# A change to a kernel

A Trainium2 kernel in raw Bass. Each change is traced through the code before it is run; then its result is given, and at the end why.

## The inputs

From the reference program:

~~~python
D_MODEL = 1024
BATCH = 1
SEQ = 256
DEPTH = 1
HEAD_DIM = 64
N_HEADS_FOX = 8
N_HEADS_MOBA = 8
FOX_WIDTH = N_HEADS_FOX * HEAD_DIM
MOBA_WIDTH = N_HEADS_MOBA * HEAD_DIM
MIX_WIDTH = FOX_WIDTH + MOBA_WIDTH
IN_WIDTH = 3 * FOX_WIDTH + 3 * MOBA_WIDTH + N_HEADS_FOX
Q_BLOCK = 128
MOBA_BLOCK = 256
MOBA_TOPK = 3
MOBA_Q_CHUNK = 64
NUM_BUCKETS = 32
MAX_DISTANCE = 128
N_EXPERTS = 32
TOP_K = 4
D_EXPERT = D_MODEL
SWIGLU_LIMIT = 7.0
SWIGLU_ALPHA = 1.702
EXPERT_ROW_BLOCK = 128
RMS_EPS = 1e-6
D_FF = 2816
F_GROUPS = 4
F_GROUP_CH = 128
F_WIDTH = F_GROUPS * F_GROUP_CH
DA_HEADS = 4
DA_HEAD_DIM = 64
DA_V_DIM = 2 * DA_HEAD_DIM
QK_WIDTH = DA_HEADS * 2 * DA_HEAD_DIM
V_WIDTH = DA_HEADS * DA_V_DIM
GATE_WIDTH = 2 * D_MODEL
IN_WIDTH_2 = F_WIDTH + 2 * QK_WIDTH + V_WIDTH + GATE_WIDTH
REL_BUCKETS = 32
REL_MAX_DIST = 128
NORM_EPS = 1e-6
SUBLN_EPS = 1e-5
_drawn_inputs = setup_inputs
def setup_inputs(seed=0):
    out = dict(first_inputs(seed))
    for name, value in second_inputs(seed + 1).items():
        if name != "x":
            out[name + "_2"] = value
    return out
def setup_inputs(seed=0):
    import zlib
    import numpy as np
    out = dict(_drawn_inputs(seed))
    spreads = {}
    factors = {'g_post_ffn': 3.39,
     'b_router': 2.841,
     'b_gate_up': 8.0,
     'b_down': 8.0,
     'ffn1_norm_2': 6.884,
     'mix_norm_2': 4.402,
     'lambda_q2_2': 37.52,
     'lambda_k2_2': 200.0,
     'subln_g_2': 179.325,
     'ffn2_norm_2': 29.562,
     'final_norm_2': 22.516,
     'rel_bias_2': 7.101,
     'lambda_k1_2': 4.118}
    for name, (base, spread) in spreads.items():
        noise = np.random.default_rng([zlib.crc32(name.encode()), seed]).standard_normal(out[name].shape)
        drawn = base * np.exp(spread * noise) if base else spread * noise
        out[name] = jnp.asarray(drawn.astype(out[name].dtype))
    for name, factor in factors.items():
        out[name] = (out[name] * factor).astype(out[name].dtype)
    return out
~~~

## The kernel

This version passes the check below. Parts that the changes do not touch are left out, as marked.

~~~python
import math
from contextlib import ExitStack
import concourse.bass as bass
import numpy as np
from concourse import mybir
F32 = mybir.dt.float32
F32R = mybir.dt.float32r
I32 = mybir.dt.int32
U32 = mybir.dt.uint32
ALU = mybir.AluOpType
ACT = mybir.ActivationFunctionType
AX = mybir.AxisListType.X
P = 128
T = 256
TT = T // P
D = 1024
KT = D // P
HALF = 512
DH = 64
NHEAD = 16
NE = 32
TOPK = 4
CH = 32
NCH = T // CH
INL = 3
QUARTERS = P // CH
QC = D // QUARTERS
# ... lines 28 to 33 left out
SLOTS = 4
# ... lines 35 to 39 left out
C_ID, C_FLIP, C_MASK, C_TRI, C_OH, C_IOTA, C_END = 0, 128, 256, 384, 896, 1152, 1280
R_C, R_GPM, R_GPF, R_F1, R_MN, R_F2, R_ADA, R_SUB, R_END = 0, 8, 16, 24, 32, 40, 48, 96, 97
# ... lines 42 to 48 left out
    for tt in range(TT):
# ... lines 50 to 62 left out
def two_blocks(nc, a, const1, const2, out):
    with ExitStack() as ctx:
        def sb(name, cols, parts=P, dt=F32):
# ... lines 66 to 68 left out
        def part(name, address, off, cols):
            return nc.alloc_sbuf_tensor_at(name, [P, cols], F32R, offset=address + 4 * off)
        sems = {}
        def sem(name):
            if name not in sems:
                sems[name] = ctx.enter_context(nc.semaphore(name))
            return sems[name]
        PS = ctx.enter_context(nc.psum_tensor("PS", [P, 8, HALF], F32))
        ring = sb("ring", SLOTS * SLAB)
        ring_at = last_address(SLOTS * SLAB)
        X = sb("X", TT * D)[:, :].rearrange("p (t d) -> p t d", t=TT)
        XNf = sb("XN", TT * D)
        xn_at = last_address(TT * D)
        XN = XNf[:, :].rearrange("p (t d) -> p t d", t=TT)
        HTf = sb("HT", KT * T)
        ht_at = last_address(KT * T)
        HT = HTf[:, :].rearrange("p (k t) -> p k t", k=KT)
        ARENA_COLS = 16512
        arena = sb("arena", ARENA_COLS)
        arena_at = last_address(ARENA_COLS)
        K1 = sb("ident", P)
        IOTA = sb("iota", P)
        ONES = sb("ones", P)
        VALS = sb("vals", 32 * 4)
        VC = sb("veccols", 104)
        AB = sb("adacols", 32)
# ... lines 95 to 100 stand in the diff
            assert off + n <= ARENA_COLS
            v = arena[0:parts, off:off + n]
            if len(shape) == 2:
                v = v.rearrange("p (a b) -> p a b", a=shape[0])
            elif len(shape) == 3:
                v = v.rearrange("p (a b c) -> p a b c", a=shape[0], b=shape[1])
            return v
        ident = K1[:, :]
        ones = ONES[:, :]
        BIAS2 = area(0, 4, TT, T)
        GGF = area(2048, D)
        GGM = area(3072, D)
        SCORE_BANK = (0, 1, 5)
# ... lines 114 to 119 left out
        TRI = area(11776, TT, T)
# ... lines 121 to 137 stand in the diff
        SGT = [[area(13272 + QC * (INL * b + c), T) for c in range(INL)] for b in range(2)]
        YS = [area(14808 + HALF * c, HALF) for c in range(INL)]
# ... lines 140 to 150 left out
        BKM = area(11776, TT * T)
# ... lines 152 to 158 stand in the diff
        MK = area(5760, TT, NE)
# ... lines 160 to 169 stand in the diff
        HTH = part("ht_high", ht_at, 0, KT * T)[:, :].rearrange("p (k t) -> p k t", k=KT)
        HTL = part("ht_low", arena_at, 2048, KT * T)[:, :].rearrange("p (k t) -> p k t", k=KT)
        HTH1 = part("ht_high_1", xn_at, 0, KT * T)[:, :].rearrange("p (k t) -> p k t", k=KT)
# ... lines 173 to 193 left out
        ADA, WIN, WOUT, MOE0 = [0, 1, 5, 6, 7, 8], [2, 3, 4], 9, 10
# ... lines 195 to 213 left out
        def slab_view(g):
            s = slot_of[g]
            return ring[:, s * SLAB:(s + 1) * SLAB].rearrange("p (k n) -> p k n", k=KT)
# ... lines 217 to 219 left out
        for part, g in enumerate(ADA):
# ... lines 221 to 237 left out
        pieces = []
        def piece(slab, kind, k0, n0):
            pieces.append((slab, kind, k0, n0))
            return len(pieces) - 1
# ... lines 242 to 248 left out
        def unit(kind, slab, n0, eng, op, dst, tt=0, gate_tile=None, gate=0, guard=0):
# ... lines 250 to 269 left out
        m0 = mark()
# ... lines 271 to 275 left out
        v_units(WIN[2], HALF, V[1])
# ... lines 277 to 282 stand in the diff
            for j in range(3):
# ... lines 284 to 299 left out
        PIECESV = len(pieces)
# ... lines 301 to 306 left out
        PIECES1 = wo_done = len(pieces)
        ffn_units(FF2)
        m4 = mark()
        down_done = [dp[2][-1] + 1 for dp in down_pieces]
# ... lines 311 to 317 stand in the diff
        expert_mm = [sem("first_half_mm"), sem("gate_up_mm"), sem("expert_down_mm")]
        slot_full = [sem(f"slot{s}_full") for s in range(SLOTS)]
# ... lines 320 to 331 left out
        def slab_wait(eng, g):
            eng.wait_ge(slot_full[slot_of[g]], full_count[g])
# ... lines 334 to 349 left out
        def load_count(eng, e):
            return eng.value_load(CNT[0:1, bass.ds(e + 1, 1)], min_val=0, max_val=T)
        def crowded(eng):
# ... lines 353 to 359 stand in the diff
            o = CH * (c % (GR // CH))
            return IOTA[:, o:o + CH]
        def spot(c):
            return places(c).rearrange("p (o j) -> p o j", o=1).to_broadcast([P, QUARTERS, CH])
        def total(tt, h):
            return PS[:, 4 + 2 * tt + h, :]
# ... lines 366 to 370 left out
        def _(sp):
# ... lines 372 to 376 left out
            def expert_slab(g):
                if (g - MOE0) % 3 == 2:
                    return slab_view(g)
                return gate_up_view(g).rearrange("p k u n -> p k (u n)")
# ... lines 381 to 387 stand in the diff
                    if MOE0 <= prev < FF1:
                        m = prev - MOE0
                        sp.wait_ge(expert_mm[m % 3], done(m // 3))
                    else:
                        sp.wait_ge(*release[prev])
                m = g - MOE0
                src = expert_source(m, m // 3) if MOE0 <= g < FF1 else sources[g]
                dst = expert_slab(g) if MOE0 <= g < FF1 else slab_view(g)[:, 0:src.shape[1], 0:src.shape[2]]
                sp.dma_start(dst, src).then_inc(slot_full[slot_of[g]], 16)
# ... lines 397 to 424 stand in the diff
                    sp.wait_ge(expert_mm[j % 3], i * (4 * INL) + done(j // 3))
                    g = MOE0 + SLOTS + j
# ... lines 427 to 440 left out
                    sp.wait_ge(sem("piece_mm"), down_done[0])
# ... lines 442 to 446 left out
            for tt in range(TT):
                sp.wait_ge(sem("result_ready"), tt + 1)
                sp.dma_start(out[0, tt * P:(tt + 1) * P, :], XN[:, tt, :]).then_inc(sem("stored"), 16)
            sp.wait_ge(sem("stored"), 16 * TT)
        @block.gpsimd
        def _(pool):
# ... lines 453 to 486 stand in the diff
                ins.then_inc(sem("pool_step"), 1)
                pool.wait_ge(sem("pool_step"), step[0])
            pool.wait_ge(sem("pos_parts"), 1)
# ... lines 490 to 506 stand in the diff
        @block.scalar
# ... lines 508 to 513 stand in the diff
                return nc.scalar.activation(out_, in_, func, **kw)
# ... lines 515 to 520 left out
            def split_until(p):
                while split[0] <= p:
                    q = split[0]
                    if q == 0 or pieces[q][0] != pieces[q - 1][0]:
                        slab_wait(act, pieces[q][0])
                    if q >= 4:
                        act.wait_ge(sem("piece_mm"), q - 3)
                    w, high, _ = piece_views(q)
                    f(high, w).then_inc(sem("split_high"), 1)
                    split[0] += 1
            def copy_units(u0, u1):
                for u in units[u0:u1]:
                    split_until(min(u["pieces"][-1] + 3, last_piece(u)))
                    if u["op"] == "mul":
                        act.wait_ge(sem("unit_D"), u["ordinal"])
                        f(HH[:, u["dst"] % FT, :], u["gate_tile"]).then_inc(sem("hid_high"), 1)
                    if u["eng"] != "A":
                        continue
                    src = PS[:, u["i"] % 4, 0:(T if u["kind"] == "T" else HALF)]
                    act.wait_ge(*u["ready"])
                    if u["guard"]:
                        act.wait_ge(sem("hid_low"), u["guard"])
                    if u["op"] == "scale":
                        ins = nc.scalar.mul(u["dst"], src, DH ** -0.5)
                    else:
                        ins = f(u["dst"], src, {"copy": ACT.Copy, "silu": ACT.Silu, "sigmoid": ACT.Sigmoid}[u["op"]])
                    ins.then_inc(sem("unit_A"), 1)
# ... lines 548 to 554 left out
                    act.wait_ge(sem("x_ver"), TT * (k - 1) + tt + 1)
# ... lines 556 to 560 left out
            def norm_columns(k, scale, bias):
# ... lines 562 to 573 left out
                        act.wait_ge(sem("ada_cols"), 2 * (k + 1))
# ... lines 575 to 579 left out
                if k == 0:
                    for half in range(2):
                        act.wait_ge(sem("ht_A"), 2 * half + 2)
                        act.wait_ge(sem("ht_D"), 2 * half + 2)
                        ks = slice(half * KT // 2, (half + 1) * KT // 2)
                        f(HTH1[:, ks, :], HT[:, ks, :]).then_inc(sem("ht1_high"), 1)
# ... lines 586 to 592 stand in the diff
# ... lines 593 to 598 left out
                norm_columns(n, scale, bias)
# ... lines 600 to 611 stand in the diff
                    if t >= 3:
                        act.wait_ge(sem("att_turned"), t - 2)
                    if t == 2:
                        act.wait_ge(sem("trow_out"), 16)
                    b, bank = t % 3, SCORE_BANK[t % 3]
# ... lines 617 to 620 left out
                if t >= 2:
                    h = t - 2
                    act.wait_ge(sem("att_turned"), h + 1)
# ... lines 624 to 631 stand in the diff
                  accum_out=RT[:, tt, 25:26])
                f(RT[:, tt, 32:64], LG[:, tt, :], ACT.Exp, bias=RT[:, tt, 24:25]).then_inc(sem("router_exp"), 1)
# ... lines 634 to 639 stand in the diff
                act.sem_inc(sem(s), 1)
# ... lines 641 to 724 left out
        def _(pe):
# ... lines 726 to 738 left out
                pe.wait_ge(sem("split_low"), p + 1)
                for tt in range(TT):
                    ins = tok_rows(p, tt, parts, kt0, bank_of(tt), first, last)
                ins.then_inc(sem("piece_mm"), 1)
            def sum_rows(todo, parts, last_kt):
                for p, kt0, h in todo[:-4]:
                    tok_piece(p, parts, kt0, lambda tt: 4 + 2 * tt + h, kt0 == 0, kt0 == last_kt)
                for tt in range(TT):
                    for p, kt0, h in todo[-4:]:
                        if tt == 0:
                            pe.wait_ge(sem("split_low"), p + 1)
                        ins = tok_rows(p, tt, parts, kt0, 4 + 2 * tt + h, kt0 == 0, kt0 == last_kt)
                        if tt == 1:
                            ins.then_inc(sem("piece_mm"), 1)
                    if tt == 0:
                        ins.then_inc(sem("first_rows_mm"), 1)
# ... lines 755 to 762 left out
                        pe.wait_ge(sem("split_low"), p + 1)
# ... lines 764 to 769 left out
                        ins.then_inc(sem("piece_mm"), 1)
# ... lines 771 to 783 left out
            def norm(k):
                turn_norm(k)
                if k >= 2:
# ... lines 787 to 827 stand in the diff
            pe.wait_ge(sem("oh_in"), 32)
            mm(PS[0:8, 5, 0:T], RB1, OH, start=True, stop=True).then_inc(sem("trow_mm"), 1)
            pe.wait_ge(sem("cond"), 1)
            pe.wait_ge(sem("ones"), 1)
            turn_norm(0)
            for part in range(2):
# ... lines 834 to 847 stand in the diff
                ins = mm(PS[0:8, 7, 0:T], FEX[:, 1, tt * 8:tt * 8 + 8], TRI[:, tt, :], start=tt == 0, stop=tt == 1)
            ins.then_inc(sem("cum_mm"), 1)
            unit_products(FORGET_SUM, m1[0], (HTH1, HTL))
            pe.wait_ge(sem("cum"), 1)
# ... lines 852 to 859 stand in the diff
# ... lines 860 to 864 left out
                    for qt in range(TT):
                        keys = P * (qt + 1)
                        bank = PS[:, b, P * qt:P * qt + keys]
# ... lines 868 to 873 left out
                    ins.then_inc(sem("att_mm"), 1)
                for fn, *arg in extra.get(t, []):
                    fn(*arg)
# ... lines 877 to 884 stand in the diff
                    mm(y[:, P:T], V[kind][:, 0, col:col + DH], pt[:, P:2 * P], start=True, stop=False)
                    mm(y[:, P:T], V[kind][:, 1, col:col + DH], pt[:, 2 * P:3 * P], start=False,
                       stop=True).then_inc(sem("att_mixed"), 1)
                if 2 <= t < NHEAD + 2:
                    h = t - 2
                    pe.wait_ge(sem("att_norm"), h + 1)
                    if h >= 2:
                        pe.wait_ge(sem("att_turned_sb"), h - 1)
# ... lines 893 to 908 stand in the diff
                        ins = nc.tensor.transpose(PS[:, 2 * tt + h, k * P:(k + 1) * P], HT[:, 4 * h + k, tt * P:(tt + 1) * P], ident)
# ... lines 910 to 915 left out
            mm(PS[0:1, 5, 2 * NE:3 * NE], ones[:, 0:1], MK[:, 1, :], start=False, stop=True).then_inc(sem("rank_mm"), 1)
            for tt in range(TT):
# ... lines 918 to 924 stand in the diff
# ... lines 925 to 985 left out
            def combine(b):
                def body(n, c):
                    for tt in range(TT):
                        for h in range(2):
                            r = slice(2 * CH * h, 2 * CH * (h + 1))
                            ins = mm(total(tt, h), SGT[b][c % INL][r, tt * P:(tt + 1) * P], YS[c % INL][r, :],
# ... lines 992 to 1009 stand in the diff
# ... lines 1010 to 1146 left out
        def _(dve):
            v = nc.vector
            step = [0]
            def link(ins):
                step[0] += 1
                ins.then_inc(sem("dve_step"), 1)
                dve.wait_ge(sem("dve_step"), step[0])
# ... lines 1154 to 1156 left out
            def split_until(p):
                while split[0] <= p:
                    q = split[0]
                    dve.wait_ge(sem("split_high"), q + 1)
                    if q >= 4:
                        dve.wait_ge(sem("piece_mm"), q - 3)
                    w, high, low = piece_views(q)
                    v.tensor_tensor(low, w, high, ALU.subtract).then_inc(sem("split_low"), 1)
                    split[0] += 1
# ... lines 1166 to 1190 left out
                        ins = v.tensor_scalar(u["dst"], src, DH ** -0.5, None, ALU.mult)
                    else:
                        ins = v.tensor_copy(u["dst"], src)
# ... lines 1194 to 1216 left out
                    dve.wait_ge(sem("ada_cols"), 2 * (k + 1))
# ... lines 1218 to 1236 left out
                        v.tensor_tensor(HTL[:, ks, :], HT[:, ks, :], HTH1[:, ks, :], ALU.subtract).then_inc(sem("ht1_low"), 1)
# ... lines 1238 to 1248 left out
                v.tensor_tensor(X[:, tt, :], X[:, tt, :], XN[:, tt, :], ALU.add).then_inc(sem("x_ver"), 1)
            def add_result(weight, n, whole, count):
                def add(tt):
                    if tt == 0 and n is not None:
                        dve.wait_ge(sem("first_rows_mm"), n)
                    else:
                        dve.wait_ge(sem(whole), count)
                    for h in range(2):
                        xs = X[:, tt, h * HALF:(h + 1) * HALF]
# ... lines 1258 to 1268 stand in the diff
                n = {0: 1, 1: 2, 3: 3, 4: 4}[part]
                if n > 1:
                    dve.wait_ge(sem("ada_cols"), n - 1)
                v.transpose(TURNED, PS[:, 6, 0:QC]).then_inc(sem("ada_row"), 1)
                dve.wait_ge(sem("ada_row"), part + 1)
                bias = VC[:, R_ADA + 8 * part:R_ADA + 8 * part + 8]
                dst = AB[:, 8 * (n - 1):8 * n]
                ins = v.tensor_tensor(dst, TURNED.rearrange("p (j r) -> p j r", r=CH)[:, :, 0], bias, ALU.add)
                if part in (1, 4):
                    link(ins)
# ... lines 1279 to 1291 stand in the diff
            dve.sem_inc(sem("trow_ready"), 1)
# ... lines 1293 to 1298 left out
            dve.wait_ge(sem("f_mm"), 1)
# ... lines 1300 to 1304 left out
            v.tensor_tensor(FEX[:, 1, :], FEX[:, 1, :], FEX[:, 0, :], ALU.subtract).then_inc(sem("forget_log"), 1)
            copy_units(FORGET, FORGET_SUM)
            dve.wait_ge(sem("cum_mm"), 1)
# ... lines 1308 to 1315 stand in the diff
                    m = ST[:, 16 + 2 * b:18 + 2 * b]
                    dve.wait_ge(sem("att_mm"), t + 1)
# ... lines 1318 to 1323 left out
                if 1 <= t <= NHEAD:
# ... lines 1325 to 1328 left out
                    link(v.reciprocal(r, ST[:, 22 + 2 * b:24 + 2 * b]))
# ... lines 1330 to 1349 stand in the diff
                link(v.tensor_copy(r[:, 8:16], IXU[:, tt, :]))
# ... lines 1351 to 1420 left out
# ... lines 1421 to 1433 stand in the diff
                for q in range(DVE_TURN):
# ... lines 1435 to 1445 left out
                    dve.wait_ge(sem("buckets_ready"), 1)
# ... lines 1447 to 1454 left out
            with crowded(dve):
                to_spare(dve, ("gate_min", "up_clip", "gated", "product", "hid", "sel_gates"))
                with dve.Fori(0, NE) as e:
                    for c in range(INL, NCH):
# ... lines 1459 to 1464 left out
# ... lines 1465 to 1470 stand in the diff
            norm_columns(2, VC[:, R_F1:R_F1 + 8], None)
# ... lines 1472 to 1560 left out
~~~

## The check

Each version is built for the chip and then run in the instruction-level simulator with its race detector on. The run must end, and the outputs must be finite and agree with the reference within bounds. A version can fail by a data race, a semaphore race, a deadlock, NaN or inf, wrong values, a read of memory that it has not written, or a refusal by the build. The simulator fills memory that was never written with NaN and refuses most reads of bytes that still belong to an earlier tile. The race detector takes semaphore waits and drains, with what follows from them, as order. Queue order serves between TensorE's matmuls and transposes, except in the row-tile case below; on another engine it does not order a compute instruction's write after an earlier compute instruction's read, whatever the distance. It also counts as data races, when nothing orders them, two engines on one PSUM bank and 32-partition quadrant, reads included; two matmuls from different row tiles of one tiling mode into one bank and quadrant; and two Pool instructions in which different Q7 cores both read or both write the same 16 partitions, the cores being counted from each operand's start partition. A wait on an engine's compute instruction covers its earlier compute instructions. Most reads of SBUF or PSUM bytes last written under another tensor's name are refused, padding included.

## Change 1, to the kernel above

~~~diff
--- before.py
+++ after.py
@@ -95,6 +95,7 @@
         ST = sb("stats", 96)
         COND = sb("cond", 8)
         CNT = ctx.enter_context(nc.sbuf_tensor("counts", [1, NE + 3], I32))
+        gate_dram = nc.dram_tensor("gate_rows", (2, D), F32, kind="Internal").ap()
         toeplitz_dram = nc.dram_tensor("toeplitz_rows", (8, 384), F32, kind="Internal").ap()
         def area(off, *shape, parts=P):
             n = int(np.prod(shape))
@@ -121,17 +122,19 @@
         TROW = area(12288, 384, parts=8)
         MASK = area(12672, P)
         FLIP = area(12800, P)
-        WF = area(12928, KT, 8)
+        WF = area(15320, KT, CH)
+        FPART = area(15576, T)
+        BCOL = area(16384, 1)
+        FOUR_ID = area(16352, CH)
         NCUM = area(12992, T)
-        BROW = area(13248, 8, parts=1)
-        TURNED = HTf[:, 0:QC]
-        GB = HTf[:, D:D + 2 * QC].rearrange("p (a b) -> p a b", a=2)
+        TURNED = area(15576, QC)
+        GB = [area(o, 2, QC) for o in (15840, 10496)]
         OH = area(4096, T, parts=NE)
         RB1 = area(4352, 8, parts=NE)
         VROWS = area(4480, P, parts=R_END)
         BK = area(12752, TT, T)
         FEX = area(10240, 3, 16)
-        MIXT = area(13272, KT, T)
+        MIXH = part("mix_high", arena_at, 13272, KT * T)[:, :].rearrange("p (k t) -> p k t", k=KT)
         GA = [area(3072 + QC * c, QC) for c in range(INL)]
         HID = [area(3840 + QC * c, KT, CH) for c in range(INL)]
         SG = [[area(13272 + QC * (INL * b + c), TT, P) for c in range(INL)] for b in range(2)]
@@ -152,7 +155,8 @@
         ESEL = [part(f"expert_rows_{j}", arena_at, 8960 + P * j, P)[:, :].rearrange("p (t i) -> p t i", t=QUARTERS)
                 for j in range(2)]
         WR = area(5120, KT, NE)
-        BRR = area(5376, NE, parts=1)
+        BRR = area(5376, NE)
+        RPART = area(9728, T)
         BDN = area(4096, D)
         GTT = area(5440, T)
         LG = area(5696, TT, NE)
@@ -160,10 +164,9 @@
         RT = area(5824, TT, 64)
         IXU = area(5952, TT, 8).bitcast(U32)
         NP = T + TT
-        POS_RAW, POS_HI, POS_LO = (arena[:, 260 * j:260 * j + NP].bitcast(I32) for j in range(3))
-        POS_HF, POS_LF = (arena[:, 780 + 260 * j:780 + 260 * j + NP] for j in range(2))
-        REL = area(1300, TT, T)
-        RTMP = area(0, TT, T)
+        POS_RAW, POS_HI, POS_LO = (XNf[:, 260 * j:260 * j + NP].bitcast(I32) for j in range(3))
+        POS_HF, POS_LF = (XNf[:, 780 + 260 * j:780 + 260 * j + NP] for j in range(2))
+        REL, RTMP, BKX = (XNf[:, o:o + TT * T].rearrange("p (a b) -> p a b", a=TT) for o in (1300, 0, 520))
         GS = area(4096, KT, T)
         HH = part("hidden_high", arena_at, 6144, FT * T)[:, :].rearrange("p (k t) -> p k t", k=FT)
         HL = part("hidden_low", ring_at, SLAB, FT * T)[:, :].rearrange("p (k t) -> p k t", k=FT)
@@ -277,6 +280,8 @@
         m1 = mark()
         FORGET, FORGET_SUM = m0[0] + 6, m0[0] + 14
         PIECES0 = len(pieces)
+        wo1_pieces = [piece(WOUT, "tok", k, h * HALF) for k in range(0, KT, 2) for h in range(2)]
+        wo1_done = len(pieces)
         down_pieces = []
         def ffn_units(base):
             used = [0] * KT
@@ -311,7 +316,6 @@
         release = {}
         for n, g in enumerate(ADA):
             release[g] = (sem("ada_rows_mm"), n + 1)
-        release[WOUT] = (sem("wo_mm"), 1)
         for p, (slab, *_) in enumerate(pieces):
             release[slab] = (sem("split_low"), p + 1)
         release[WFA] = release[WFA + 1] = (sem("branches_mm"), KT)
@@ -353,7 +357,7 @@
             eng.wait_ge(sem("routed"), 1)
             return eng.If(eng.value_load(CNT[0:1, NE + 2:NE + 3], min_val=0, max_val=T) > CH * INL)
         def last_piece(u):
-            return next(n for n in (PIECES0, PIECESV, PIECES1, len(pieces)) if u["pieces"][-1] < n) - 1
+            return next(n for n in (PIECES0, wo1_done, PIECESV, PIECES1, len(pieces)) if u["pieces"][-1] < n) - 1
         def turned(chunk):
             return chunk.rearrange("p (i k) -> p k i", k=KT)
         def places(c):
@@ -381,7 +385,7 @@
             def load(g):
                 prev = slab_before[g]
                 if g == MOE0 + 1:
-                    sp.wait_ge(sem("piece_mm"), PIECES0)
+                    sp.wait_ge(sem("piece_mm"), wo1_done)
                 elif g == WOUT2:
                     sp.wait_ge(sem("piece_mm"), down_done[0])
                 elif prev is not None:
@@ -397,28 +401,21 @@
             def small(dst, src, s):
                 sp.dma_start(dst, src).then_inc(sem(s), 16)
             with nc.allow_non_contiguous_dma(reason="a few small vectors"):
-                small(VROWS[R_C:R_C + 8], a["c"].rearrange("o (k p) -> (o k) p", p=P), "vec_in")
-                for r, n in ((R_GPM, "g_pre_mix"), (R_GPF, "g_pre_ffn"), (R_F1, "ffn1_norm_2"), (R_MN, "mix_norm_2"),
-                             (R_F2, "ffn2_norm_2"), (R_ADA, "b_ada"), (R_SUB, "subln_g_2")):
-                    v = a[n].rearrange("o (k p) -> (o k) p", p=P)
-                    small(VROWS[r:r + v.shape[0]], v, "vec_in")
-                small(K1[:, :], const1[:, C_ID:C_ID + P], "k_in")
+                for g in ADA[0:1]:
+                    load(g)
                 small(X, a["x"][0].rearrange("(t p) d -> p t d", p=P), "x_in")
-                small(OH, const1[0:NE, C_OH:C_OH + T], "oh_in")
-                small(RB1, a["rel_bias"], "oh_in")
-                for g in range(WOUT + SLOTS):
+                for g in (*range(1, WOUT + 1), MOE0 + 2):
                     load(g)
                 sp.wait_ge(*release[WOUT])
                 small(WR, a["w_router"][0].rearrange("(k p) n -> p k n", p=P), "router_in")
-                small(BRR, a["b_router"], "router_in")
+                small(BRR, bass.AP(tensor=a["b_router"].tensor, offset=a["b_router"].offset, ap=[[0, P], [1, NE]]), "router_in")
                 for t in range(QUARTERS):
                     small(BDN[CH * t:CH * (t + 1)], a["b_down"][0], "bdn_in")
                 for t in range(QUARTERS):
                     small(BGU_RAW[CH * t:CH * (t + 1)].rearrange("p (u n) -> p u n", u=2),
                           a["b_gate_up"][0].rearrange("e (u n) -> e u n", u=2)[:, :, t * QC:(t + 1) * QC], "bgu_in")
-                pos = a["positions_2"]
-                small(POS_RAW[:, 0:T], bass.AP(tensor=pos.tensor, offset=pos.offset, ap=[[0, P], [1, T]]), "pos_in")
-                small(POS_RAW[:, T:NP], pos.rearrange("o (t p) -> p (o t)", p=P), "pos_in")
+                for g in (MOE0, MOE0 + 1, MOE0 + 3):
+                    load(g)
             load(WOUT + SLOTS)
             with sp.Fori(0, NE // 4 - 1) as i:
                 for j in range(12):
@@ -453,34 +450,40 @@
             def load(dst, src, s):
                 with nc.allow_non_contiguous_dma(reason="a few small vectors"):
                     pool.dma_start(dst, src).then_inc(sem(s), 16)
+            pool.memset(WF, 0.0).then_inc(sem("wf_zero"), 1)
+            pool.memset(BCOL, 0.0).then_inc(sem("wf_zero"), 1)
+            pool.wait_ge(sem("wf_zero"), 2)
+            load(WF[:, :, 0:8], a["w_in"][0][:, 3 * D:3 * D + 8].rearrange("(k p) n -> p k n", p=P), "wf_in")
+            load(BCOL[0:8], a["b_forget"].rearrange("o n -> n o"), "wf_in")
             pool.memset(NCUM, 0.0).then_inc(sem("ncum_zero"), 1)
+            pool.wait_ge(sem("trow_ready"), 1)
+            pool.dma_start(toeplitz_dram, TROW).then_inc(sem("trow_out"), 16)
             load(MASK, const1[:, C_MASK:C_MASK + P], "mask_in")
             load(FLIP, const1[:, C_FLIP:C_FLIP + P], "mask_in")
-            load(WF, a["w_in"][0][:, 3 * D:3 * D + 8].rearrange("(k p) n -> p k n", p=P), "wf_in")
-            load(BROW, a["b_forget"], "wf_in")
             load(VALS[:, :].rearrange("p (o n) -> p o n", o=1),
                  bass.AP(tensor=a["rel_bias_2"].tensor, offset=a["rel_bias_2"].offset, ap=[[0, P], [P, 1], [1, P]]),
                  "vals_in")
-            pool.wait_ge(sem("trow_ready"), 1)
-            pool.dma_start(toeplitz_dram, TROW).then_inc(sem("trow_out"), 16)
+            def gate_rows(n, part, g):
+                for t in range(QUARTERS):
+                    for j, (w, o) in enumerate(((a["b_ada"], part * D), (a[g], 0))):
+                        load(GB[n][CH * t:CH * (t + 1), j, :],
+                             bass.AP(tensor=w.tensor, offset=w.offset + o + t * QC, ap=[[0, CH], [1, QC]]), "gb_in")
+            def gate_spread(n, dst):
+                pool.wait_ge(sem("ada_row"), 3 if n == 0 else 6)
+                for t in range(QUARTERS):
+                    pool.dma_start(gate_dram[n:n + 1, t * QC:(t + 1) * QC], GB[n][CH * t:CH * t + 1, 0, :]).then_inc(sem("gg_out"), 16)
+                pool.wait_ge(sem("gg_out"), 16 * QUARTERS * (n + 1))
+                load(dst, bass.AP(tensor=gate_dram.tensor, offset=gate_dram.offset + n * D, ap=[[0, P], [1, D]]), f"gg_in_{n}")
+            gate_rows(0, 2, "g_post_mix")
+            pool.wait_ge(sem("forget_log"), 1)
             pool.wait_ge(sem("trow_out"), 16)
             load(TOEP, bass.AP(tensor=toeplitz_dram.tensor, offset=toeplitz_dram.offset,
                                ap=[[1, P], [384, 8], [1, T]]), "toep_in")
-            for n, (part, g) in enumerate(((2, "g_post_mix"), (5, "g_post_ffn"))):
-                if n == 0:
-                    pool.wait_ge(sem("ht1_low"), 2)
-                    pool.wait_ge(sem("f_mm"), 1)
-                else:
-                    pool.wait_ge(sem("spread_mm"), 2)
-                for t in range(QUARTERS):
-                    for j, (w, o) in enumerate(((a["b_ada"], part * D), (a[g], 0))):
-                        load(GB[CH * t:CH * (t + 1), j, :],
-                             bass.AP(tensor=w.tensor, offset=w.offset + o + t * QC, ap=[[0, CH], [1, QC]]), "gb_in")
-            pool.wait_ge(sem("wo_mm"), 1)
-            pool.memset(SGT[1][0], 0.0).then_inc(sem("rows_zero"), 1)
-            pool.wait_ge(sem("rows_zero"), 1)
-            pool.memset(YS[0], 0.0).then_inc(sem("rows_zero"), 1)
-            pool.wait_ge(sem("rows_zero"), 2)
+            pool.wait_ge(sem("piece_mm"), PIECES0)
+            pos = a["positions_2"]
+            load(POS_RAW[:, 0:T], bass.AP(tensor=pos.tensor, offset=pos.offset, ap=[[0, P], [1, T]]), "pos_in")
+            load(POS_RAW[:, T:NP], pos.rearrange("o (t p) -> p (o t)", p=P), "pos_in")
+            gate_spread(0, GGM)
             step = [0]
             def link(ins):
                 step[0] += 1
@@ -490,17 +493,29 @@
             for tt in range(TT):
                 link(pool.tensor_scalar(REL[:, tt, :], POS_HF[:, 0:T], POS_HF[:, T + tt:T + tt + 1], 65536.0,
                                         ALU.subtract, ALU.mult))
-            link(pool.tensor_copy(BK[:, 0, :], POS_LF[:, 0:T]))
+            link(pool.tensor_copy(BKX[:, 0, :], POS_LF[:, 0:T]))
             for tt in (1, 0):
-                link(pool.tensor_scalar(BK[:, tt, :], BK[:, 0, :], POS_LF[:, T + tt:T + tt + 1], None, ALU.subtract))
-            link(pool.tensor_tensor(REL, REL, BK, ALU.add))
-            link(pool.tensor_scalar(BK, REL, 0.0, 16.0, ALU.is_gt, ALU.mult))
-            link(pool.tensor_scalar(RTMP, BK, 0.125, -1.0, ALU.mult, ALU.add))
+                link(pool.tensor_scalar(BKX[:, tt, :], BKX[:, 0, :], POS_LF[:, T + tt:T + tt + 1], None, ALU.subtract))
+            link(pool.tensor_tensor(REL, REL, BKX, ALU.add))
+            link(pool.tensor_scalar(BKX, REL, 0.0, 16.0, ALU.is_gt, ALU.mult))
+            link(pool.tensor_scalar(RTMP, BKX, 0.125, -1.0, ALU.mult, ALU.add))
             link(pool.tensor_tensor(REL, REL, RTMP, ALU.mult))
             for step_at in TWO_SIDED:
                 link(pool.tensor_scalar(RTMP, REL, float(step_at), None, ALU.is_ge))
-                link(pool.tensor_tensor(BK, BK, RTMP, ALU.add))
-            pool.memset(BIAS2, 0.0).then_inc(sem("buckets_ready"), 1)
+                link(pool.tensor_tensor(BKX, BKX, RTMP, ALU.add))
+            pool.wait_ge(sem("att_mm"), NHEAD)
+            link(pool.tensor_copy(BK, BKX))
+            link(pool.memset(BIAS2, 0.0))
+            pool.sem_inc(sem("buckets_ready"), 1)
+            pool.wait_ge(sem("att_turned"), NHEAD)
+            pool.wait_ge(sem("att_turned_sb"), NHEAD)
+            pool.wait_ge(sem("att_mixed"), NHEAD)
+            gate_rows(1, 5, "g_post_ffn")
+            pool.wait_ge(sem("piece_mm"), wo1_done)
+            link(pool.memset(SGT[1][0], 0.0))
+            link(pool.memset(YS[0], 0.0))
+            pool.sem_inc(sem("rows_zero"), 1)
+            gate_spread(1, GGF)
             pool.wait_ge(sem("x_ver"), 4 * TT)
             load(FNR, bass.AP(tensor=a["final_norm_2"].tensor, offset=a["final_norm_2"].offset, ap=[[0, P], [1, D]]),
                  "fnr_in")
@@ -508,6 +523,13 @@
         def _(act):
             def load(dst, src, s):
                 act.dma_start(dst, src).then_inc(sem(s), 16)
+            for r, n in ((R_C, "c"), (R_GPM, "g_pre_mix"), (R_GPF, "g_pre_ffn"), (R_F1, "ffn1_norm_2"), (R_MN, "mix_norm_2"),
+                         (R_F2, "ffn2_norm_2"), (R_ADA, "b_ada"), (R_SUB, "subln_g_2")):
+                rows_of = a[n].rearrange("o (k p) -> (o k) p", p=P)
+                load(VROWS[r:r + rows_of.shape[0]], rows_of, "vec_in")
+            load(K1[:, :], const1[:, C_ID:C_ID + P], "k_in")
+            load(OH, const1[0:NE, C_OH:C_OH + T], "oh_in")
+            load(RB1, a["rel_bias"], "oh_in")
             load(IOTA[:, :], const1[:, C_IOTA:C_IOTA + P], "tri_in")
             load(TRI, const1[:, C_TRI:C_TRI + 2 * T].rearrange("p (t n) -> p t n", t=TT), "tri_in")
             def f(out_, in_, func=ACT.Copy, **kw):
@@ -586,7 +608,7 @@
             def post_norm_and_norm(k, n, scale, bias):
                 for tt in range(TT):
                     if k == 0:
-                        act.wait_ge(*((sem("first_rows_mm"), 1) if tt == 0 else (sem("wo_mm"), 1)))
+                        act.wait_ge(*((sem("first_rows_mm"), 1) if tt == 0 else (sem("piece_mm"), wo1_done)))
                     for h in range(2):
                         b = 2 * tt + h
                         f(XN[:, tt, h * HALF:(h + 1) * HALF], total(tt, h), ACT.Square,
@@ -600,12 +622,19 @@
             act.wait_ge(sem("veccols"), 1)
             f(COND[:, :], VC[:, 0:8], ACT.Sigmoid).then_inc(sem("cond_sig"), 1)
             norm(0, AB[:, 8:16], AB[:, 0:8])
-            copy_units(m0[0], FORGET)
+            copy_units(m0[0], m0[0] + 2)
+            act.wait_ge(sem("f_part_mm"), 1)
+            act.wait_ge(sem("wf_in"), 32)
+            f(FPART, PS[:, 7, 0:T], ACT.Identity, bias=BCOL).then_inc(sem("f_part"), 1)
+            copy_units(m0[0] + 2, FORGET)
             act.wait_ge(sem("forget_abs"), 1)
             f(FEX[:, 2, :], FEX[:, 0, :], ACT.Exp, scale=-1.0).then_inc(sem("forget_exp"), 1)
             act.wait_ge(sem("forget_one"), 1)
             f(FEX[:, 0, :], FEX[:, 2, :], ACT.Ln).then_inc(sem("forget_ln"), 1)
             copy_units(FORGET, m1[0])
+            def mix_high(j):
+                act.wait_ge(sem("att_mixed"), 2 * j + 2)
+                f(MIXH[:, j, :], PS[:, 4, 0:T]).then_inc(sem("mix_high"), 1)
             for t in range(NHEAD + 2):
                 if t < NHEAD:
                     act.wait_ge(sem("att_max"), t + 1)
@@ -624,8 +653,17 @@
                     if h >= 2:
                         act.wait_ge(sem("att_mixed"), h - 1)
                     f(PRT[h % 2], PS[:, 2 + h % 2, 0:3 * P]).then_inc(sem("att_turned_sb"), 1)
+                if t >= 4 and t % 2 == 0:
+                    mix_high(t // 2 - 2)
+                if t == NHEAD - 3:
+                    split_until(PIECES0 + 3)
+            mix_high(NHEAD // 2 - 1)
+            split_until(wo1_done - 1)
             load_root()
+            act.wait_ge(sem("buckets_ready"), 1)
             post_norm_and_norm(0, 1, AB[:, 24:32], AB[:, 16:24])
+            act.wait_ge(sem("router_part_mm"), 1)
+            f(RPART, PS[:, 4, 0:T]).then_inc(sem("router_part"), 1)
             for tt in range(TT):
                 act.wait_ge(sem("router_max"), tt + 1)
                 f(RT[:, tt, 16:20], RT[:, tt, 0:4], ACT.Exp, bias=RT[:, tt, 24:25],
@@ -634,6 +672,8 @@
             for h in range(2):
                 act.wait_ge(sem("htok_mm"), 3 + h)
                 f(XN[:, 1, h * HALF:(h + 1) * HALF], PS[:, 2 + h, :]).then_inc(sem("htok_A"), 1)
+            act.wait_ge(sem("gates_mm"), 1)
+            f(GTT, PS[:, 6, 0:T]).then_inc(sem("gates_sb"), 1)
             act.wait_ge(sem("bgu_in"), 16 * QUARTERS)
             f(BGU_PARTS[0], BGU_RAW).then_inc(sem("bgu_high"), 1)
             for s in ("sig", "sgt_sb", "y_A"):
@@ -787,41 +827,22 @@
                     return
                 pe.wait_ge(sem("ht_A"), 4 * (k + 1))
                 pe.wait_ge(sem("ht_D"), 4 * (k + 1))
-            def by_token(lhs, g, s):
-                w = slab_view(g)
-                for tt in range(TT):
-                    for h in range(2):
-                        for k in range(KT):
-                            ins = mm(PS[:, 4 + 2 * tt + h, :], lhs[:, k, tt * P:(tt + 1) * P],
-                                     w[:, k, h * HALF:(h + 1) * HALF], start=k == 0, stop=k == KT - 1,
-                                     skip_group_check=True)
-                    if tt == 0:
-                        ins.then_inc(sem("first_rows_mm"), 1)
-                ins.then_inc(s, 1)
             def ada_rows(part):
                 slab_wait(pe, ADA[part])
-                if part:
+                if part == 5:
+                    pe.wait_ge(sem("x_ver"), 1)
+                elif part:
                     pe.wait_ge(sem("ada_row"), part)
+                bank = 5 if part == 5 else 6
                 w = slab_view(ADA[part])
                 wide = part in (2, 5)
                 mixed = w.rearrange("p k (j t i) -> p k j t i", j=KT, t=QUARTERS)
                 for k in range(KT):
                     for t in range(QUARTERS):
-                        dst = PS[CH * t:CH * (t + 1), 6, 0:QC]
+                        dst = PS[CH * t:CH * (t + 1), bank, 0:QC]
                         ins = mm(dst if wide else dst.rearrange("p (j i) -> p j i", j=KT), COND[:, k:k + 1].to_broadcast([P, CH]),
                                  w[:, k, t * QC:(t + 1) * QC] if wide else mixed[:, k, :, t, :], start=k == 0, stop=k == KT - 1)
                 ins.then_inc(sem("ada_rows_mm"), 1)
-            def ada_spread(part, h):
-                if h == 0:
-                    pe.wait_ge(sem("ada_row"), part + 1)
-                    if part == 5:
-                        pe.wait_ge(sem("gg_half"), 2)
-                else:
-                    pe.wait_ge(sem("gg_half"), 1 if part == 2 else 3)
-                for t in (2 * h, 2 * h + 1):
-                    ins = mm(PS[:, 7, (t % 2) * QC:(t % 2 + 1) * QC], ident[:, CH * t:CH * t + 1].to_broadcast([P, P]),
-                             GB[:, 0, :], start=True, stop=True)
-                ins.then_inc(sem("spread_mm"), 1)
             pe.wait_ge(sem("vec_in"), 16 * 8)
             pe.wait_ge(sem("k_in"), 16)
             nc.tensor.transpose(PS[:, 7, 0:R_END], VROWS, ident[0:R_END, 0:R_END]).then_inc(sem("vec_mm"), 1)
@@ -834,14 +855,21 @@
                 ada_rows(part)
             pe.wait_ge(sem("ht_A"), 4)
             pe.wait_ge(sem("ht_D"), 4)
+            def few_columns(bank, w):
+                for k in range(KT):
+                    t = k % QUARTERS
+                    ins = mm(PS[CH * t:CH * (t + 1), bank, 0:T], w[:, k, :], HT[:, k, :], start=k < QUARTERS, stop=k >= QUARTERS)
+                return ins
             pe.wait_ge(sem("wf_in"), 32)
+            few_columns(7, WF).then_inc(sem("f_part_mm"), 1)
+            pe.wait_ge(sem("ht1_low"), 2)
+            unit_products(m0[0], m0[0] + 4, (HTH1, HTL))
+            pe.wait_ge(sem("f_part"), 1)
+            pe.wait_ge(sem("four_id"), 1)
             for tt in range(TT):
-                for k in range(KT):
-                    mm(PS[:, 7, tt * 8:tt * 8 + 8], HT[:, k, tt * P:(tt + 1) * P], WF[:, k, :], start=k == 0, stop=False)
-                ins = mm(PS[:, 7, tt * 8:tt * 8 + 8], ones[0:1, :], BROW, start=False, stop=True)
+                ins = mm(PS[:, 7, tt * 8:tt * 8 + 8], FPART[:, tt * P:(tt + 1) * P], FOUR_ID[:, 0:8], start=True, stop=True)
             ins.then_inc(sem("f_mm"), 1)
-            pe.wait_ge(sem("ht1_low"), 2)
-            unit_products(m0[0], FORGET_SUM, (HTH1, HTL))
+            unit_products(m0[0] + 4, FORGET_SUM, (HTH1, HTL))
             pe.wait_ge(sem("forget_log"), 1)
             pe.wait_ge(sem("tri_in"), 32)
             for tt in range(TT):
@@ -852,8 +880,7 @@
             pe.wait_ge(sem("unit_A"), m1[1])
             pe.wait_ge(sem("unit_D"), m1[2])
             pe.wait_ge(sem("mask_in"), 32)
-            extra = {1: [(ada_rows, 2)], 2: [(ada_spread, 2, 0)], 3: [(ada_spread, 2, 1)], 4: [(ada_rows, 3)],
-                     6: [(ada_rows, 4)], 8: [(ada_rows, 5)], 9: [(ada_spread, 5, 0)], 10: [(ada_spread, 5, 1)]}
+            extra = {1: [(ada_rows, 2)], 4: [(ada_rows, 3)], 7: [(ada_rows, 4)]}
             for t in range(NHEAD + 3):
                 if t < NHEAD:
                     b, kind, j, o = SCORE_BANK[t % 3], t // 8, (t % 8) // 2, DH * (t % 2)
@@ -877,8 +904,8 @@
                 if t >= 3:
                     h = t - 3
                     pe.wait_ge(sem("att_turned_sb"), h + 1)
-                    if h >= 2:
-                        pe.wait_ge(sem("att_out"), h - 1)
+                    if h % 2 == 0 and h:
+                        pe.wait_ge(sem("mix_low"), h // 2)
                     o, kind, col = DH * (h % 2), h // 8, (h % 8) * DH
                     pt, y = PRT[h % 2], PS[DH * (h % 2):DH * (h % 2) + DH, 4, :]
                     mm(y[:, 0:P], V[kind][:, 0, col:col + DH], pt[:, 0:P], start=True, stop=True)
@@ -893,16 +920,15 @@
                     for n in range(3):
                         ins = nc.tensor.transpose(PS[:, 2 + h % 2, n * P:(n + 1) * P], PR[h % 3][:, n * P:(n + 1) * P], ident)
                     ins.then_inc(sem("att_turned"), 1)
-            pe.wait_ge(sem("att_out"), NHEAD)
-            pe.wait_ge(sem("gg_half"), 4)
-            slab_wait(pe, WOUT)
-            by_token(MIXT, WOUT, sem("wo_mm"))
+            pe.wait_ge(sem("mix_low"), NHEAD // 2)
+            sum_rows([(p, n // 2 * 2, n % 2) for n, p in enumerate(wo1_pieces)], (MIXH, HTH), KT - 2)
+            ada_rows(5)
             norm(1)
             pe.wait_ge(sem("router_in"), 32)
+            few_columns(4, WR).then_inc(sem("router_part_mm"), 1)
+            pe.wait_ge(sem("router_part"), 1)
             for tt in range(TT):
-                for k in range(KT):
-                    mm(PS[:, 4 + 3 * tt, 0:NE], HT[:, k, tt * P:(tt + 1) * P], WR[:, k, :], start=k == 0, stop=False)
-                mm(PS[:, 4 + 3 * tt, 0:NE], ones[0:1, :], BRR, start=False, stop=True).then_inc(sem("router_mm"), 1)
+                mm(PS[:, 7 - tt, 0:NE], RPART[:, tt * P:(tt + 1) * P], FOUR_ID, start=True, stop=True).then_inc(sem("router_mm"), 1)
             for tt in range(TT):
                 for h in range(2):
                     for k in range(4):
@@ -918,7 +944,17 @@
                 for t in range(QUARTERS):
                     ins = mm(PS[CH * t:CH * (t + 1), 6, tt * P:(tt + 1) * P], GT[:, tt, 0:NE], ident, start=True, stop=True)
             ins.then_inc(sem("gates_mm"), 1)
+            def down_bias(tt, h):
+                r = slice(CH * (2 * tt + h), CH * (2 * tt + h + 1))
+                mm(total(tt, h), GTT[r, tt * P:(tt + 1) * P], BDN[r, h * HALF:(h + 1) * HALF],
+                   start=True, stop=False, skip_group_check=True)
+            pe.wait_ge(sem("gates_sb"), 1)
+            pe.wait_ge(sem("bdn_in"), 16 * QUARTERS)
+            for tt, h in ((0, 0), (1, 0), (1, 1)):
+                down_bias(tt, h)
             pe.wait_ge(sem("routed"), 1)
+            pe.wait_ge(sem("ada_row"), 6)
+            down_bias(0, 1)
             for s in ("xt_mm", "first_half_mm", "gate_up_mm", "sgt_mm", "expert_down_mm", "combined"):
                 pe.sem_inc(sem(s), 1)
             pe.wait_ge(sem("htok_A"), 2)
@@ -992,18 +1028,10 @@
                                      start=False, stop=False, skip_group_check=True)
                     ins.then_inc(sem("combined"), 1)
                 return body
-            pe.wait_ge(sem("rows_zero"), 2)
+            pe.wait_ge(sem("rows_zero"), 1)
             n = load_count(pe, 0)
             pe.wait_ge(sem("sel"), 2)
             chunks(pe, n, 0, gather, [sem("xt_mm")])
-            pe.wait_ge(sem("gates_sb"), 1)
-            pe.wait_ge(sem("bdn_in"), 16 * QUARTERS)
-            for tt in range(TT):
-                for h in range(2):
-                    r = slice(CH * (2 * tt + h), CH * (2 * tt + h + 1))
-                    ins = mm(total(tt, h), GTT[r, tt * P:(tt + 1) * P], BDN[r, h * HALF:(h + 1) * HALF],
-                             start=True, stop=False, skip_group_check=True)
-            ins.then_inc(sem("bias_out_mm"), 1)
             pe.wait_ge(sem("bgu_low"), 1)
             with pe.Fori(0, NE // PE_TURN) as i:
                 for q in range(PE_TURN):
@@ -1258,11 +1286,11 @@
                         ins = stt(xs, PS[:, 4 + 2 * tt + h, :], weight, xs, ALU.mult, ALU.add)
                     ins.then_inc(sem("x_ver"), 1)
                 return add
-            def ada_row(part, gb):
+            def ada_row(part, n):
                 dve.wait_ge(sem("ada_rows_mm"), part + 1)
-                dve.wait_ge(sem("gb_in"), gb)
-                b, g = GB[:, 0, :], GB[:, 1, :]
-                link(v.tensor_tensor(b, PS[:, 6, 0:QC], b, ALU.add))
+                dve.wait_ge(sem("gb_in"), 128 * (n + 1))
+                b, g = GB[n][:, 0, :], GB[n][:, 1, :]
+                link(v.tensor_tensor(b, PS[:, 5 if part == 5 else 6, 0:QC], b, ALU.add))
                 v.tensor_tensor(b, b, g, ALU.mult).then_inc(sem("ada_row"), 1)
             def ada_cols(part):
                 dve.wait_ge(sem("ada_rows_mm"), part + 1)
@@ -1279,13 +1307,13 @@
                     g = VC[:, R_GPM:R_GPM + 8] if part == 1 else VC[:, R_GPF:R_GPF + 8]
                     ins = stt(dst, dst, 1.0, g, ALU.add, ALU.mult)
                 ins.then_inc(sem("ada_cols"), 1)
-            def gg_half(part, h):
-                dve.wait_ge(sem("spread_mm"), 1 + h + (2 if part == 5 else 0))
-                gg = GGM if part == 2 else GGF
-                v.tensor_copy(gg[:, h * HALF:(h + 1) * HALF], PS[:, 7, :]).then_inc(sem("gg_half"), 1)
             v.memset(ones, 1.0).then_inc(sem("ones"), 1)
             dve.wait_ge(sem("vec_mm"), 1)
             v.tensor_copy(VC[:, 0:R_END], PS[:, 7, 0:R_END]).then_inc(sem("veccols"), 1)
+            dve.wait_ge(sem("k_in"), 16)
+            link(v.tensor_tensor(FOUR_ID, ident[:, 0:CH], ident[:, CH:2 * CH], ALU.add))
+            link(v.tensor_tensor(FOUR_ID, FOUR_ID, ident[:, 2 * CH:3 * CH], ALU.add))
+            v.tensor_tensor(FOUR_ID, FOUR_ID, ident[:, 3 * CH:4 * CH], ALU.add).then_inc(sem("four_id"), 1)
             dve.wait_ge(sem("trow_mm"), 1)
             v.tensor_copy(TROW[:, 0:T], PS[0:8, 5, 0:T])
             link(v.memset(TROW[:, T:384], NEG))
@@ -1308,8 +1336,17 @@
             dve.wait_ge(sem("ncum_zero"), 1)
             v.tensor_scalar(NCUM[0:8, :], PS[0:8, 7, 0:T], -1.0, None, ALU.mult).then_inc(sem("cum"), 1)
             copy_units(FORGET_SUM, m1[0])
-            extra = {1: (ada_row, 2, 128), 2: (gg_half, 2, 0), 3: (gg_half, 2, 1), 4: (ada_cols, 3),
-                     6: (ada_cols, 4), 8: (ada_row, 5, 256), 9: (gg_half, 5, 0), 10: (gg_half, 5, 1)}
+            def position_parts():
+                dve.wait_ge(sem("pos_in"), 32)
+                v.tensor_scalar(POS_HI, POS_RAW, 16, None, ALU.arith_shift_right)
+                link(v.tensor_scalar(POS_LO, POS_RAW, 65535, None, ALU.bitwise_and))
+                v.tensor_copy(POS_HF, POS_HI)
+                v.tensor_copy(POS_LF, POS_LO).then_inc(sem("pos_parts"), 1)
+            def mix_low(j):
+                dve.wait_ge(sem("mix_high"), j + 1)
+                v.tensor_tensor(HTH[:, j, :], PS[:, 4, 0:T], MIXH[:, j, :], ALU.subtract).then_inc(sem("mix_low"), 1)
+            extra = {1: (ada_row, 2, 0), 3: (position_parts,), 4: (ada_cols, 3), 7: (ada_cols, 4),
+                     NHEAD - 2: (split_until, PIECES0 + 3)}
             for t in range(NHEAD + 3):
                 if t < NHEAD:
                     b, bank = t % 3, SCORE_BANK[t % 3]
@@ -1330,20 +1367,21 @@
                     v.tensor_scalar(PR[b][:, 0:P], PR[b][:, 0:P], r[:, 0:1], None, ALU.mult)
                     v.tensor_scalar(PR[b][:, P:3 * P], PR[b][:, P:3 * P], r[:, 1:2], None,
                                     ALU.mult).then_inc(sem("att_norm"), 1)
-                if t >= 3:
-                    h = t - 3
-                    o = DH * (h % 2)
-                    dve.wait_ge(sem("att_mixed"), h + 1)
-                    v.tensor_copy(MIXT[o:o + DH, h // 2, :], PS[o:o + DH, 4, 0:T]).then_inc(sem("att_out"), 1)
+                if t >= 4 and t % 2 == 0:
+                    mix_low(t // 2 - 2)
+            split_until(wo1_done - 1)
+            dve.wait_ge(sem("gg_in_0"), 16)
             for tt in range(TT):
                 post_norm_rows(0, GGM, tt)
                 norm_rows(1, tt)
             norm_columns(1, AB[:, 24:32], AB[:, 16:24])
             dve.wait_ge(sem("tri_in"), 32)
+            dve.wait_ge(sem("router_in"), 32)
+            ada_row(5, 1)
             for tt in range(TT):
                 r = RT[:, tt, :]
                 dve.wait_ge(sem("router_mm"), tt + 1)
-                link(v.tensor_copy(LG[:, tt, :], PS[:, 4 + 3 * tt, 0:NE]))
+                link(v.tensor_tensor(LG[:, tt, :], PS[:, 7 - tt, 0:NE], BRR, ALU.add))
                 link(v.max(r[:, 0:8], LG[:, tt, :]))
                 v.tensor_scalar(r[:, 24:25], r[:, 0:1], -1.0, None, ALU.mult).then_inc(sem("router_max"), 1)
                 link(v.max_index(IXU[:, tt, :], r[:, 0:8], LG[:, tt, :]))
@@ -1421,13 +1459,6 @@
             link(v.tensor_copy(ROW_ID[:, :, 0:NE], ident.rearrange("p (t e) -> p t e", t=QUARTERS)))
             expert_row(ESEL[0], 0)
             chunks(dve, n, 0, spread(0), [sem("xt_sb")])
-            dve.wait_ge(sem("gates_mm"), 1)
-            v.tensor_copy(GTT, PS[:, 6, 0:T]).then_inc(sem("gates_sb"), 1)
-            dve.wait_ge(sem("pos_in"), 32)
-            v.tensor_scalar(POS_HI, POS_RAW, 16, None, ALU.arith_shift_right)
-            link(v.tensor_scalar(POS_LO, POS_RAW, 65535, None, ALU.bitwise_and))
-            v.tensor_copy(POS_HF, POS_HI)
-            v.tensor_copy(POS_LF, POS_LO).then_inc(sem("pos_parts"), 1)
             dve.wait_ge(sem("bgu_high"), 1)
             v.tensor_tensor(BGU_PARTS[1], BGU_RAW, BGU_PARTS[0], ALU.subtract).then_inc(sem("bgu_low"), 1)
             with dve.Fori(0, NE // DVE_TURN) as i:
@@ -1465,6 +1496,7 @@
                         spread(0)(n, c)
                         products(n, c)
                 dve.wait_ge(sem("combined"), spare(NE - 1, NCH - 1))
+            dve.wait_ge(sem("gg_in_1"), 16)
             for tt in range(TT):
                 post_norm_rows(1, GGF, tt)
                 norm_rows(2, tt)
~~~

### Trace

1. Hunks in order.
 - Adds `gate_dram` (2 x 1024).
 - Moves arena areas: `WF` 15320, `FPART`/`TURNED` 15576, `GB` 15840 and 10496, `FOUR_ID` 16352, `BCOL` 16384, `MIXH` 13272, `RPART` 9728. Position buffers and `BKX` go into `XNf`.
 - Adds eight `wo1_pieces` and `wo1_done`; drops `release[WOUT]` on `wo_mm`; extends `last_piece`; the `MOE0 + 1` gate becomes `wo1_done`.
 - SP: reordered slab loads, broadcast `BRR`, positions moved out.
 - Pool: zeroed `WF`/`BCOL`, `gate_rows`, `gate_spread`, bucket work earlier, `rows_zero` now 1.
 - ACT: small loads, `FPART`, `mix_high`, `RPART`, `GTT` copies.
 - PE: `few_columns`, `sum_rows` for the output projection, `ada_rows(5)` in bank 5, `down_bias` before the experts.
 - DVE: `FOUR_ID`, `position_parts`, `mix_low`, `ada_row(5, 1)`, logits plus `BRR`, `gg_in_1` wait.

2. Arena sums: `MIXH` ends at 13272 + 2048 = 15320, where `WF` starts (256, to 15576). `FPART` and `TURNED` end at 15832, `GB[0]` spans 15840 to 16352, `FOUR_ID` ends at 16384, and `BCOL` is one column below 16512. Only `FPART` and `TURNED` share bytes. ACT writes `FPART` after `f_part_mm`, which needs HT, which needs `ada_cols` 2; DVE rewrites `TURNED` at t = 4, after its wait on `f_mm`. That pair is ordered.

3. Does the gate path count right? `gate_rows` issues 4 x 2 DMAs, so 128, matching `128 * (n + 1)`. Parts 0, 1, 2 bring `ada_row` to 3, and parts 3, 4, 5 to 6, as `gate_spread` waits. `gate_rows(0)` stands before `forget_log`, so `ada_row(2)` at t = 1 gets its data. `gg_out` reaches 64 and 128. The DRAM read follows the full count.

4. Position work in XN: `HTH1` occupies XN until the units finish, and Pool waits `piece_mm >= PIECES0` before loading positions. `POS_HF` (780 to 1038) is overwritten by `BKX` (520 to 1032) only after both linked `REL` instructions. `POS_LF` starts at 1040 and stays intact. `BK` at 12752 overlaps MASK, FLIP and NCUM, and is written after `att_mm` 16. ACT squares into XN after `buckets_ready`. All ordered.

5. Mixing: for j = 0, `mix_high` waits `att_mixed` 2, DVE waits `mix_high` 1 and writes `HTH[:, 0]`, and PE at h = 2 waits `mix_low` 1 before touching bank 4 again. The middle pair h = 8 waits 4, the last pair is closed by `NHEAD // 2` = 8. ACT and DVE reads of bank 4 are serialized by `mix_high`.

6. `sum_rows`: n = 0..7 gives kt0 0,0,2,2,4,4,6,6 and h alternating, matching the piece order. The first four go through `tok_piece`, the last four increment on tt = 1, so `piece_mm` rises by 8. `first_rows_mm` rises once as before.

7. Does the weaker `release[WOUT]` let `WR`/`BDN` land too early? It is `split_low` of the last piece, PIECES0 + 7, whose DVE split waited `piece_mm >= PIECES0 + 4`. PE is then past all attention products. The address of `BGU_RAW` is left out, so its overlap with `MIXH` stays open.

8. SP slab loads, run by hand. `WOUT, MOE0 = 9, 10` and `SLOTS = 4`. Before the change, `range(WOUT + SLOTS)` loaded 0 to 12, then `load(WOUT + SLOTS)` loaded 13, and the loop starts at `MOE0 + SLOTS + j` = 14. After the change: `ADA[0:1]` loads 0; `(*range(1, WOUT + 1), MOE0 + 2)` loads 1 to 9 and 12; `(MOE0, MOE0 + 1, MOE0 + 3)` loads 10, 11 and 13. The context line `load(WOUT + SLOTS)` still follows, and 9 + 4 = 13. Slab 13 is loaded twice.

9. Can something hold the second load back? In `load(13)`, `slab_before[13]` gives the same `prev`, and its wait is already met since the first load passed it. `sp.dma_start(dst, src).then_inc(slot_full[slot_of[g]], 16)` is issued at once, to the same slot and with no wait on the first copy. The Trainium skill's DMA page states that two DMAs through the same engine or queue are not ordered on their writes; only the completion semaphore orders them. So two writes to the same ring bytes are unordered.

10. What follows in that slot? PE waits `full_count[13]`, which the first copy alone can meet, or a mix of engine increments from both, as the same page warns for two DMAs sharing one semaphore. The second write may then land under PE's reads. The next load in that slot waits for expert matmuls, not for the second copy, and later counts stand 16 high, so a later wait can pass before its slab lands. The values of the duplicate are equal, so the first damage is the unordered access, with a semaphore ambiguity beside it.

11. Remaining places. `few_columns` starts k 0..3 in four column groups and stops k 4..7 in the same groups; `FOUR_ID` sums the four. `down_bias` starts banks 4, 6, 7: bank 6 is read by ACT into GTT before `gates_sb`, and logits in bank 7 were read before the gates existed. Bank 5 waits for `routed` and `ada_row` 6. `BCOL` is zeroed on all partitions before its eight values arrive. `ada_rows(5)` waits `x_ver` 1, so bank 5's token tile 0 has been consumed. Each of these has its order.

12. Weighing: the duplicated slab 13 is certain on every schedule. Its first sign comes when the second DMA writes a slot the first is still writing, before any consumer needs the inflated count. A data race is the forecast; a semaphore race report on `slot_full` is the nearest alternative, and wrong expert weights would come only later.

Verdict before the run: it fails with a data race (chance of passing: 6 in 100).

### Result

The version failed with a data race.

~~~text
RaceCondition: Single-core race (core 0)
WRITE(ring) without proper synchronization with prior op WRITE(ring) that updates slot1_full to 80, but this WRITE only waited on slot1_full >= 64. Both are SDMA packets (numbered per (queue, engine) ring, over the whole run, in the order their producers registered them): prior is packets on HWDGE queue of SP (qSPDynamicHW) engines 0,1,2,3,4,5,6,7,8,9,10,11,12,13,14,15 (#24 on engine 0); current is packets on HWDGE queue of SP (qSPDynamicHW) engines 0,1,2,3,4,5,6,7,8,9,10,11,12,13,14,15 (#25 on engine 0): same ring (engine 0), but no packet from #24 up to (not including) #25 carries DMB or WB, [cut]
Prior Instruction I-103 :  SP DMACopy wait:S[split_low]>=32 out=[dt.float32@ring_set+8192:[[32768, 128], [1, 8192]]] in=[dt.float32@in_w_gate_up_set+2097152:[[16384, 128], [1, 8192]]] queue=qSPDynamicHW mode=Copy oob_is_err=True cce_op=AluOpType.bypass single_packet=False ant_dge_precooked=True  update:S[slot1_full]+=16
Current Instruction I-105 :  SP DMACopy wait:S[split_low]>=32 out=[dt.float32@ring_set+8192:[[32768, 128], [1, 8192]]] in=[dt.float32@in_w_gate_up_set+2097152:[[16384, 128], [1, 8192]]] queue=qSPDynamicHW mode=Copy oob_is_err=True cce_op=AluOpType.bypass single_packet=False ant_dge_precooked=True  update:S[slot1_full]+=16
~~~

## Trying a fix

Steps 8 and 9 found it. I-103 is `load(MOE0 + 3)` in the new tuple and brings `slot1_full` to 80. I-105 is the kept `load(WOUT + SLOTS)`: same `ring` bytes, same source, same `split_low` wait of 32, implying only `slot1_full` 64. One of the two must go.

~~~diff
--- before.py
+++ after.py
@@ -417,5 +417,4 @@
                 for g in (MOE0, MOE0 + 1, MOE0 + 3):
                     load(g)
-            load(WOUT + SLOTS)
             with sp.Fori(0, NE // 4 - 1) as i:
                 for j in range(12):
~~~

Slabs 0 to 13 are now each loaded once, and the loop goes on from slab 14, so the unordered write and the surplus 16 on `slot1_full` both vanish. The patch adds no wait. The risk is a second fault behind the first: the moved arena areas, the early bias matmuls, or the overlap of `BGU_RAW` with left-out areas. The printed orders check out, so a pass is likelier than not. Chance of passing: 66 in 100.

The patched version passed the check.

The run confirms that the second load of slab 13 was the fault and that no other one fails the check; on a chip the patched version was not run. The patch cures it: one load goes, no order is added, and nothing of the change is given up. Dropping `MOE0 + 3` from the tuple would mend the same place, since the two loads stand next to each other.

## Why change 1 failed

Within one queue of one DMA engine, a later packet's write is not ordered after an earlier packet's write, as the Trainium skill's DMA page bears out; a wait for the earlier DMA's full completion count orders them. Before the change, `range(WOUT + SLOTS)` stopped at slab 12, so the load after it was the only one of slab 13.

On a chip the equal bytes make the overlap alone harmless; the surplus count could likely let a later wait pass before its slab lands.

The trace in hindsight. Steps 8 and 9 decided it, and they hold.

Step 2's "Only `FPART` and `TURNED` share bytes" holds only among the areas it names: `YS[1]`, at 14808 + 512, spans 15320 to 15832, over `WF` and `FPART`, and `YS[2]` reaches 16344, over `GB[0]`.

The semaphore ambiguity of step 10 is absent from the patched version; its "later counts stand 16 high" assumes a `full_count` line that is left out. Step 7 left `BGU_RAW` against `MIXH` open; the patched version keeps those lines, so the check does not object to them.

To carry over. When a preload range is replaced by explicit slab lists, write out every index loaded, including the untouched load after the list and the loop's first index, and confirm that each appears exactly once, since a repeat shifts the slot's semaphore count and, with no wait on the first copy, overwrites the slot unordered.
